# Gated attention and recurrent hybrid block with split-precision matrix products

A Trainium2 kernel in Tile, and a series of changes to it. Each change is traced through the code, then its result is given.

The kernel normalises and modulates x, computes the first K and Q chunks and V, and then runs 23 `Pair` objects, each a two-by-two block product built from seven smaller products. `run` emits at most one product per slot into the four PSUM banks `bk`, then the steps fixed to that slot by `at_slot` or `ahead`, then fillers from the three `waiting` lists. Operands are split into a high and a low part, and three matmuls per chunk restore the precision. `gate_row` builds the output gate in the background, and the recurrent gates wait until `"gate" in W`. Data order comes from the tracked accesses of each tile, from slot reuse per tag, and from the order in which the Python code emits instructions.

## The inputs

The reference program's inputs, by name, type and shape:

~~~text
x: float32 [1, 1024, 1024]
c: float32 [1, 1024]
positions: int32 [1, 1024]
w_ada: float32 [1, 1024, 3072]
b_ada: float32 [1, 3072]
norm_g: float32 [1, 1024]
w_in: float32 [1, 1024, 6656]
attn_sinks: float32 [1, 16]
conv_w: float32 [1, 4, 1024]
conv_b: float32 [1, 1024]
rg_wa: float32 [1, 4, 256, 256]
rg_ba: float32 [1, 1024]
rg_wx: float32 [1, 4, 256, 256]
rg_bx: float32 [1, 1024]
rg_lambda: float32 [1, 1024]
w_attn_proj: float32 [1, 1024, 1024]
w_rnn_proj: float32 [1, 1024, 1024]
w_out: float32 [1, 1024, 1024]
final_g: float32 [1024]
~~~

## The kernel

This version passes the check below. Parts that the changes do not touch are left out, as marked.

~~~python
import math
from contextlib import ExitStack, nullcontext
from itertools import chain
import numpy as np
import concourse.bass as bass
import concourse.tile as tile
from concourse import mybir
from concourse.masks import make_identity
from concourse._compat import with_exitstack
F32 = mybir.dt.float32
F32R = mybir.dt.float32r
U32 = mybir.dt.uint32
I32 = mybir.dt.int32
BF16 = mybir.dt.bfloat16
AF = mybir.ActivationFunctionType
ALU = mybir.AluOpType
AX = mybir.AxisListType
PSUM = bass.MemoryType.PSUM
P = 128
S = 1024
D = 1024
KC = 8
HALF = 512
NH = 16
NG = 4
EPS = 1e-6
ROT = 16
THETA = 500000.0
PK_BG, PK_BSH, PK_BSC, PK_NG, PK_CW, PK_CB, PK_BA, PK_BX, PK_LAM = (
    0, 8, 16, 24, 32, 64, 72, 80, 88)
PK_N = 96
PAD_R = 480
PAD_S = 512
# ... lines 34 to 39 left out
SL = [slice(0, HALF), slice(HALF, S)]
@with_exitstack
def tile_hybrid_block(ctx, tc, x, x_t, pk, rows, posr, posi, c_row, w_ss, w_gate, w_main, w_v,
                      w_g, w_ap, w_rp, w_out, out):
    nc = tc.nc
    V, A, G, T = nc.vector, nc.scalar, nc.gpsimd, nc.tensor
    def dma(dst, src, eng=nc.sync):
        dst, src = (a.bitcast(F32) if a.dtype == F32R else a for a in (dst, src))
        return eng.dma_start(dst, src)
# ... lines 49 to 52 left out
    def pool(st, name, bufs=1, **kw):
        return st.enter_context(tc.tile_pool(name=name, bufs=bufs, reuse_waits="tile", **kw))
    const = ctx.enter_context(tc.tile_pool(name="const", bufs=1))
    w_ctx = ExitStack()
    pad = w_ctx.enter_context(tc.tile_pool(name="pad", bufs=1, side="right"))
    pad.tile([P, PAD_R // 4], F32, name="pad_r")
    wp = w_ctx.enter_context(tc.tile_pool(name="wp", bufs=1, side="right"))
    pb_ctx = ExitStack()
    pb = pb_ctx.enter_context(tc.tile_pool(name="pb", bufs=1, space=PSUM, side="right"))
    bk = [pb.tile([P, HALF], F32, name=f"bk{i}")[:] for i in range(4)]
    psm_ctx = ExitStack()
    psm = pool(psm_ctx, "psm", bufs=2, space=PSUM)
    pk_t = const.tile([P, PK_N], F32, name="pk_t")
    ident = const.tile([P, P], F32, name="ident")
    rbig = const.tile([P, S], BF16, name="rbig")
    gate_bc = const.tile([P, 2, HALF], F32, name="gate_bc")
    wq = [const.tile([P, 2, 256], F32, name=f"wq{i}") for i in range(4)]
    def pcol(base, i):
        return pk_t[:, base + i:base + i + 1]
    def load_half(src):
        t = wp.tile([P, HALF], F32, tag="r", name="r", bufs=6)
        dma(t[:] if len(src.shape) == 2 else t[:].rearrange("p (a t) -> p a t", a=2), src)
        return t[:]
    def slot():
        return (wp.tile([P, HALF], F32R, tag="wh", name="wh", bufs=5),
                wp.tile([P, HALF], F32R, tag="wl", name="wl", bufs=5))
# ... lines 79 to 112 left out
    hba = ctx.enter_context(tc.tile_pool(name="hba", bufs=1))
    h_ctx = ExitStack()
    hb = ctx.enter_context(tc.tile_pool(name="hb", bufs=1))
    b12_ctx = ExitStack()
    b12 = b12_ctx.enter_context(tc.tile_pool(name="b12", bufs=1, side="right"))
    hh, hl, whole = [], [], {}
    for kc in range(KC):
        for lst, nm in ((hh, "hh"), (hl, "hl")):
            if kc < 4:
                a = hba.tile([P, HALF], F32R, name=f"{nm}a{kc}")
                b = b12.tile([P, HALF], F32R, name=f"{nm}b{kc}")
                lst.append([a[:], b[:]])
            else:
                a = hb.tile([P, S], F32R, name=f"{nm}{kc}")
                lst.append([a[:, SL[0]], a[:, SL[1]]])
                whole[nm, kc] = a[:]
    xx = b12_ctx.enter_context(tc.tile_pool(name="xx", bufs=1, side="right"))
    hx = h_ctx.enter_context(tc.tile_pool(name="hx", bufs=8))
    r_bc, xlast = (hx.tile([P, S], F32, tag="X", name=n_) for n_ in ("r_bc", "xlast"))
    xT = [xx.tile([P, S], F32, name=f"xT{kc}") if kc % 4 == 3 else
          hx.tile([P, S], F32, tag="X", name="xT") for kc in range(KC)]
    def mm_k(ps, w, kc, terms="hl", xh=hh, xl=hl):
        h, l = w[kc // 4]
        c0 = (kc % 4) * P
        w_h, w_l = h[:, c0:c0 + P], l[:, c0:c0 + P]
        prods = [(w_h, xh), (w_l, xh)] if "h" in terms else []
        if "l" in terms:
            prods.append((w_h, xl))
        for ww, xx in prods:
            for hf in range(2):
                mm = T.matmul(ps[hf], ww, xx[kc][hf],
                              start=(kc == 0 and ww is w_h and xx is xh),
                              stop=(kc == KC - 1 and xx is xl))
        return mm
    def new_ps():
        t = psm.tile([P, 1024], F32, tag="main", name="pmain")
        return [t[:, SL[0]], t[:, SL[1]]]
    order = ExitStack()
    ET = mybir.EngineType
# ... lines 152 to 154 left out
    with ExitStack() as st:
        sp = pool(st, "start", side="right")
        first = [tuple(sp.tile([P, HALF], F32R, name=f"{n}0{i}") for n in ("wh", "wl"))
                 for i in range(4)]
        one = sp.tile([P, P], F32, name="one")
        c_bc = sp.tile([P, D + 1], F32, name="c_bc")
        trn = sp.tile([P, 2, 64], F32, name="trn")
        csn = sp.tile([P, 3, 64], F32, name="csn")
        posr_t = sp.tile([P, 65], F32, name="posr_t")
        mods = sp.tile([P, 16], F32, name="mods")
        gsc = sp.tile([P, 8], F32, name="gsc")
        root = sp.tile([P, 1], F32, name="root")
        eps = sp.tile([P, 1], F32, name="eps")
        rr = sp.tile([P, 8], F32, name="rr")
        sp.tile([P, PAD_S // 4], F32, name="pad_s")
# ... lines 170 to 174 left out
        def load_a(kc, a):
            wa_t = sp.tile([P, D + 1], F32, tag="wada", name="wada", bufs=7)
# ... lines 177 to 179 left out
            for a in range(2):
                load_a(kc, a)
        def load_wh(i, h):
            halfw[i, h] = load_half(w_main[(0, 1, 3, 2)[i]][:, SL[h]])
        def load_xt(kc):
            dma(xT[kc][:], x_t[kc * P:(kc + 1) * P, :])
        def load_x0(i):
            t = xlast if i == 6 else sp.tile([P, D + 1], F32, tag="wada", name="xt", bufs=7)
# ... lines 188 to 204 left out
        def modulate(kc, a):
            jk = sp.tile([P, D + 1], BF16, tag="junk2", name="jk")
# ... lines 207 to 216 left out
        def tiny(name, n=64):
            return sp.tile([P, n], F32, name=name)
        def square(i):
            junk = sp.tile([P, D], BF16, tag="junk", name="junk")
            A.activation(junk[:], xt[i], AF.Square, accum_out=rr[:, i:i + 1])
        def square_v(i):
            jk = sp.tile([P, D + 1], BF16, tag="junk2", name="jk")
# ... lines 224 to 324 left out
        def turn(kc, hf):
            for j in range(4):
                T.transpose(raw[kc][:, j * P:(j + 1) * P],
                            xt[4 * hf + j][:, kc * P:(kc + 1) * P], ident[:])
        def spread(hf, ps):
            for j in range(4):
                T.transpose(ps[:, j * P:(j + 1) * P],
# ... lines 332 to 335 left out
        def high(kc, hf):
            A.activation(hh[kc][hf], xT[kc][:, SL[hf]] if kc else raw[0], AF.Identity,
                         scale=gsc[:, kc:kc + 1], bias=mods[:, kc:kc + 1])
        def affine(kc, hf=None):
            dst = xT[kc][:] if hf is None else xT[kc][:, SL[hf]]
            A.activation(dst, dst if hf is None else raw[0], AF.Identity,
# ... lines 342 to 431 left out
        for kc in range(1, KC):
# ... lines 433 to 458 left out
            if kc == 1:
                for hf in range(2):
                    terms_of(kc, hf, range(4), "h")
            elif kc < KC - 1:
                for k, terms in ((1, "l"), (2, "h")) if kc == 2 else ((kc, "h"), (kc - 1, "l")):
                    for w, ps in starts:
                        mm_k(ps, w, k, terms=terms)
            else:
                last = [starts[i] for i in (3, 2, 0, 1)]
                for w, ps in last:
                    mm_k(ps, w, kc, terms="h")
                for w, ps in last:
                    for k in (kc - 1, kc):
                        mm_k(ps, w, k, terms="l")
            if kc in (5, 6, 7):
                for i in ((0,), (1,), (2, 3))[kc - 5]:
# ... lines 475 to 479 left out
    nh = dict((i, hn.tile([P, S], F32R, name=f"nh{i}")) for i in (7, 6, 5, 4, 3, 2, 1, 0))
# ... lines 481 to 486 left out
    def differences(i):
        b11, b12_ = xT[i][:, SL[0]], xT[i][:, SL[1]]
        b21, b22 = xT[i + 4][:, SL[0]], xT[i + 4][:, SL[1]]
        V.tensor_tensor(out=b11, in0=b11, in1=b12_, op=ALU.subtract)
        V.tensor_tensor(out=b12_, in0=b12_, in1=b22, op=ALU.subtract)
        V.tensor_tensor(out=b22, in0=b22, in1=b11, op=ALU.add)
        V.tensor_tensor(out=b21, in0=b21, in1=b22, op=ALU.subtract)
    def operand(t):
        A.copy(nh[t][:], xT[t][:])
    def operand_low(t):
        nl[t] = hx.tile([P, S], F32R, tag="X", name="nl")
        V.tensor_tensor(out=nl[t][:], in0=xT[t][:], in1=f32(nh[t][:]), op=ALU.subtract)
        one, two = ((nh[t][:, s_], nl[t][:, s_]) for s_ in SL)
        for lst, o in ((NT1, one), (NT3, two)) if t < 4 else ((NT4, one), (T2, two)):
            lst.append(o)
    W = {}
    rope_ctx = ExitStack()
    rpp = pool(rope_ctx, "rope")
    ctab = rpp.tile([P, S], F32, name="ctab")
    stab = rpp.tile([64, S], F32, name="stab")
    G.memset(ctab[64:128, :], 1.0)
    W["mgt"] = const.tile([P, P], U32, name="mgt")
    mf = rpp.tile([P, HALF], F32, tag="rh", name="mf", bufs=2)[:, :P]
# ... lines 510 to 517 left out
    def blk(w=HALF):
        return stp.tile([P, HALF], F32, tag="c", name="c", bufs=5)[:, :w]
    def rope_a(src, th, dst):
        t = {}
        def f1():
            t["sw"], t["ra"] = blk(), blk()
            V.tensor_tensor(out=t["ra"], in0=src(), in1=ctab[:, SL[th]], op=ALU.mult)
            A.copy(t["sw"][0:32, :], src()[32:64, :])
            A.copy(t["sw"][32:64, :], src()[0:32, :])
        def f2():
            sw = t["sw"][0:64, :]
            V.tensor_tensor(out=sw, in0=sw, in1=stab[:, SL[th]], op=ALU.mult)
            V.tensor_tensor(out=t["ra"][0:64, :], in0=t["ra"][0:64, :], in1=sw, op=ALU.add)
        return [("AD", 1.16, 0.69, f1), ("D", 0, 1.38, f2)] + rope_b(
            lambda: t["ra"], th, dst, 0)
    def rope_b(src, th, dst, r0=P):
        t = {}
        def f1():
            t["h"] = rpp.tile([P, HALF], F32R, tag="rh", name="rhi", bufs=2)
            A.copy(t["h"][:], src())
        def f2():
            t["l"] = rpp.tile([P, HALF], F32R, tag="rl", name="rlo", bufs=2)
            V.tensor_tensor(out=t["l"][:], in0=src(), in1=f32(t["h"][:]), op=ALU.subtract)
            dma(dst[r0:r0 + P, SL[th]], t["h"][:])
            dma(dst[r0 + 2 * P:r0 + 3 * P, SL[th]], t["l"][:])
        return [("A", 0.62, 0, f1), ("D", 0, 0.69, f2)]
# ... lines 544 to 553 left out
    fixed = {}
    waiting = [], [], []
    def background(d):
        for n, todo in enumerate(waiting * 3):
            while todo and callable(todo[0]) and todo[0]():
                todo.pop(0)
# ... lines 560 to 563 left out
            if (not a or max(Load.act, Load.pe) + a <= end) and (
                    not v or max(Load.dve, Load.pe) + v <= end):
                for st_ in todo.pop(0):
                    put(st_)
    def slots(d):
        t = []
        def f():
            t.append(W["slot"])
            return W["slot"] >= t[0] + d
        return f
    def at_slot(t, *steps):
        for i, st_ in enumerate(steps):
            for one in st_ if isinstance(st_, list) else [st_]:
                fixed.setdefault(t + i, []).append(one)
    def ahead(t, *steps):
        for i, st_ in enumerate(steps):
            fixed.setdefault(t + i, [])[:0] = st_ if isinstance(st_, list) else [st_]
    SLOT, GATE = 2.75, 5.5
    ROOMY = (59, 63), (117, 124)
    def product(ps, w, b, first=True):
        h, l = w
        for kc in range(4):
            c = slice(kc * P, (kc + 1) * P)
            for i, (ww, xx_) in enumerate(((h, 0), (l, 0), (h, 1))):
                W["pe"] = T.matmul(ps, ww[:, c], b[kc][xx_],
                                   start=(first and kc == 0 and i == 0),
                                   stop=(kc == 3 and i == 2), skip_group_check=not first)
    class Pair:
        def __init__(self, c, sinks, scale=1.0):
            self.c, self.sinks, self.scale = c, sinks, scale
        def place(self, s, par, last, put_):
            b1, b2, b3 = bk[0], bk[1 + par], bk[3]
            R, O, sc = {}, {}, self.scale
            self.ops, self.banks = O, (b1, b2, b3, bk[2 - par])
            def load(n):
                i, j = int(n[1]) - 1, int(n[2]) - 1
                return "S", 0, 0, lambda: R.__setitem__(
                    n, load_half(w_main[self.c + i][:, SL[j]]))
            def tsum(dst, a, b, op):
                def f():
                    R[dst] = wp.tile([P, HALF], F32, tag="ws", name="ws", bufs=3)[:]
                    V.tensor_tensor(out=R[dst], in0=R[a], in1=R[b], op=op)
                return "D", 0, 0.69, f
            def hi(n):
                def f1():
                    O[n] = slot()
                    cast(O[n], R[n], sc)
                return "A", 0.62, 0, f1
            def lo(n):
                return "D", 0, 0.69, lambda: rest(O[n], R[n], sc)
            SUB, ADD = ALU.subtract, ALU.add
            at_slot(s - 6, [load("A11"), load("A21")], load("A22"), load("A12"))
            put_(s - 2, [hi("A11"), tsum("S1", "A21", "A22", ADD)],
                 [hi("S1"), lo("A11"), tsum("S2", "S1", "A11", SUB)],
                 [lo("S1"), tsum("S3", "A21", "A11", SUB)],
                 hi("S2"),
                 [hi("A12"), lo("S2"), tsum("S4", "S2", "A12", SUB)],
                 [hi("S4"), lo("A12")], [hi("S3"), lo("S4")], lo("S3"))
            at_slot(s + (5 if last else 7), hi("A22"), lo("A22"))
            T_ = {}
            def keep(n, src):
                def f():
                    T_[n] = stp.tile([P, HALF], F32, tag=n, name=n)
                    A.copy(T_[n][:], src)
                return "A", 0.58, 0, f
            at_slot(s + 1, ("A", 0.58, 0, lambda: A.copy(b1, b2)))
            at_slot(s + 2, keep("p5", b3))
            at_slot(s + 4, keep("u2", b2))
            at_slot(s + 5, *self.sinks["C11"](lambda: b1))
            def join(out_, n, a, b):
                def f():
                    T_[n] = out_()
                    V.tensor_tensor(out=T_[n], in0=a(), in1=b(), op=SUB)
                return "D", 0, 0.69, f
            d12, k12 = self.sinks["C12"]
            d22, k22 = self.sinks["C22"]
            at_slot(s + 6, join(d12, "C12", lambda: T_["u2"][:], lambda: b3),
                    *k12(lambda: T_["C12"]))
            at_slot(s + 7, join(d22, "C22", lambda: b2, lambda: T_["p5"][:]),
                    *k22(lambda: T_["C22"]))
            if last:
                def add():
                    V.tensor_tensor(out=T_["u2"][:], in0=T_["u2"][:], in1=self.banks[3], op=ADD)
                at_slot(s + 7, keep("u2", b2), ("D", 0, 0.69, add),
                        *self.sinks["C21"](lambda: T_["u2"][:]))
            else:
                at_slot(s + self.sinks.get("late", 10), *self.sinks["C21"](lambda: b2))
# ... lines 651 to 664 left out
    def tanh_sinks(dst, silu):
        def steps(j, th):
            def sink(s):
                t = {}
                def f1():
                    t["t"] = blk()
                    A.activation(t["t"], s(), AF.Tanh, scale=0.5)
                    if not silu:
                        dma(dst[j][:, SL[th]], t["t"], G if "att" in W else nc.sync)
                def f2():
                    V.scalar_tensor_tensor(out=t["t"], in0=t["t"], scalar=1.0, in1=s(),
                                           op0=ALU.add, op1=ALU.mult)
                    store(dst[j][:, SL[th]], t["t"])
                return [("A", 0.62, 0, f1)] + ([("D", 0, 0.69, f2)] if silu else [])
            return sink
        return {"C11": steps(0, 0), "C12": (blk, steps(0, 1)), "C21": steps(1, 0),
                "C22": (blk, steps(1, 1))}
    def place(pairs):
        for i, p in enumerate(pairs):
            p.place(7 * i, (i + len(pairs) + 1) % 2, i == len(pairs) - 1,
                    ahead if i and pairs[i - 1] in Q else at_slot)
    def run(pairs, extra):
        n = len(pairs)
        for t in range(-6, 7 * n + 14):
            i, k = divmod(t, 7)
            q = {0: (0, "A11", B11, 1, True), 1: (0, "S1", NT1, 2, True),
                 2: (-1, "A22", NT4, 1, False), 3: (0, "S2", T2, 1, False),
                 4: (0, "A12", B21, 0, False), 5: (0, "S4", B22, 2, False),
                 6: (0, "S3", NT3, 1, False)}[k]
            if t == 7 * n:
                q = -1, "A22", NT4, 3, True
            d = 0.0
            if 0 <= i + q[0] < n and t <= 7 * n:
                d = extra()
                p = pairs[i + q[0]]
                product(p.banks[q[3]], p.ops[q[1]], q[2], q[4])
                d += SLOT
            W["slot"] = t
            for st_ in fixed.pop(t, ()):
                put(st_)
            if d:
                background(d)
                Load.pe += d
            if d or t > 7 * n:
                yield
# ... lines 710 to 718 left out
    def xr_sinks(hb):
        xr = {}
        def row(ic):
            if "rn" not in W:
                open_rnn()
            if ic not in xr:
                xr[ic] = W["rn"].tile([P, S], F32, tag="xa", name="xr", bufs=2)
            return xr[ic]
        def copy(ic):
            return lambda s: [("A", 0.58, 0, lambda: A.copy(row(ic)[:, SL[0]], s()))]
        def half(ic):
            return lambda: row(ic)[:, SL[1]]
        def conv(ic):
            def add(s):
                c, t = 2 * hb + ic, {}
                x_ = xr[ic]
                def base():
                    t["xc"] = W["rn"].tile([P, S], F32, tag="xc", name="xc", bufs=2)
                    A.activation(t["xc"][:], x_[:], AF.Identity,
                                 scale=pcol(PK_CW + 24, c), bias=pcol(PK_CB, c))
                def tap(k):
                    o = t["xc"][:, 3 - k:]
                    V.scalar_tensor_tensor(out=o, in0=x_[:, :S - 3 + k],
                                           scalar=pcol(PK_CW + 8 * k, c), in1=o,
                                           op0=ALU.mult, op1=ALU.add)
                def hi():
                    t["h"] = W["rn"].tile([P, S], F32R, tag="xa", name="xch", bufs=2)
                    A.copy(t["h"][:], t["xc"][:])
                def lo():
                    t["l"] = W["rn"].tile([P, S], F32R, tag="xcl", name="xcl", bufs=2)
                    V.tensor_tensor(out=t["l"][:], in0=t["xc"][:], in1=f32(t["h"][:]),
                                    op=ALU.subtract)
                    W["xc", hb, ic] = (t["h"], t["l"], t["xc"])
                taps = [("D", 0, 1.28, lambda k=k: tap(k)) for k in (2, 1, 0)]
                waiting[1].extend([lambda: c < 2 or W.get(("used", c - 2), 1e9) <= max(
                                       Load.act, Load.pe) + 0.7,
                                   [("A", 1.06, 0, base)], slots(1), *[[t_] for t_ in taps]])
                load0, split0 = gate_weights(hb, 0)
                if ic == 1:
                    waiting[1].append(load0)
                waiting[1].extend([slots(1), [("A", 1.06, 0, hi)], slots(1),
                                   [("D", 0, 1.22, lo)]])
                if ic == 1:
                    waiting[1].extend(split0 + [lambda: start_gates(hb)])
            return add
        def c12(s):
# ... lines 765 to 771 left out
    def gate_weights(hb, oc):
        t = {}
        def f0():
            t["r"] = load_half(w_g[2 * hb + oc])
        def f1():
            t["w"] = slot()
            cast(t["w"], t["r"])
        def f2():
            rest(t["w"], t["r"])
            W["gw", hb, oc] = t["w"]
            W["ready", hb, oc] = max(Load.act, Load.dve) + 0.4
        return [("S", 0, 0, f0)], [[("A", 0.62, 0, f1)], slots(1), [("D", 0, 0.69, f2)]]
# ... lines 784 to 791 left out
    def start_gates(hb):
        load1, split1 = gate_weights(hb, 1)
        c0, c1 = after_gates(hb, 0), after_gates(hb, 1)
        asks.extend([lambda: ask(hb, 0), lambda: ask(hb, 1)])
        waiting[0].extend([lambda: "gate" in W, asks[-2]])
        if hb < 3:
            one, two = [], [asks[-1]]
            for todo, steps_ in ((one, c0), (two, c1)):
                for i, step in enumerate(steps_):
                    todo.extend(step + [slots(1)])
                    if todo is one and i == 1:
                        todo.append(lambda: second(hb))
            waiting[0].extend(one + two)
        else:
            gap = [None]
            for item in ([[lambda: W.setdefault("rush", True)], c0[0], gap, c0[1],
                          [lambda: second(hb)], c0[2], c0[3], gap, c0[4], c0[5], gap, c0[6],
                          [lambda: ask(hb, 1)], c1[0], c0[7], gap, c0[8], c1[1], c0[9], c1[2],
                          c1[3], gap, c1[4], c1[5], gap, c1[6], c1[7], gap, c1[8], c1[9]]):
                waiting[0].extend([slots(1)] if item is gap else item)
        waiting[1].extend([load1, slots(2)] + split1)
        return True
    def extra():
# ... lines 815 to 820 left out
        for which in range(2):
            ps = psm.tile([P, 1024], F32, tag="main", name="pgate")
# ... lines 823 to 832 left out
        if (hb, oc) == (3, 1):
            for c in (KC - 2, KC - 1):
                W["gg", c] = W["rn"].tile([P, S], F32, tag="xcl", name="gg", bufs=2)
                dma(W["gg", c][:], sgr_d[c])
        return GATE
    def after_gates(hb, oc):
        c, t = 2 * hb + oc, {}
        def tl(n, tag=None, dt=F32):
            late = c == KC - 1 and n in ("rz", "it")
            t[n] = (W["rn"] if late else gate_pool()).tile(
                [P, S], dt, tag="xa" if late else tag or n, name=n, bufs=2 if late else 1)
            return t[n][:]
# ... lines 845 to 848 left out
        def d1():
            V.scalar_tensor_tensor(out=t["rz"][:], in0=t["rz"][:], scalar=pcol(PK_BSH, c),
                                   in1=rbig[:], op0=ALU.mult, op1=ALU.max)
        def d2():
            V.tensor_tensor(out=t["it"][:], in0=t["it"][:], in1=W["xc", hb, oc][2][:],
                            op=ALU.mult)
            W["used", c] = Load.dve
        def a3():
            A.activation(tl("th"), t["rz"][:], AF.Tanh)
        def a4():
            A.activation(tl("av"), t["rz"][:], AF.Exp, scale=-1.0)
        def a5():
            A.activation(t["rz"][:], t["av"][:], AF.Square)
        def d3():
            V.scalar_tensor_tensor(out=t["th"][:], in0=t["rz"][:], scalar=1.0, in1=t["th"][:],
                                   op0=ALU.add, op1=ALU.mult)
        def a6():
            A.activation(t["th"][:], t["th"][:], AF.Sqrt, scale=2.0 ** 20)
            A.activation(pcol(PK_BG, 0), pcol(PK_BG, 0), AF.Sigmoid)
        def d4():
            V.scalar_tensor_tensor(out=t["it"][:], in0=t["th"][:], scalar=2.0 ** -10,
                                   in1=t["it"][:], op0=ALU.mult, op1=ALU.mult)
            if hb < 3:
                dma(tl("gg", "th"), sgr_d[c])
            else:
                t["gg"] = W["gg", c]
# ... lines 875 to 891 left out
    def gate_row():
        gm = pool(gm_ctx, "gm", side="right")
        t = {}
        def load(c):
            t[c] = gm.tile([P, D], F32 if c < KC else I32, tag="stage", name="wg", bufs=2)
            dma(t[c][:], w_gate[c * P:(c + 1) * P, :] if c < KC else posi.to_broadcast([P, S]))
        def start():
            t["c"] = gm.tile([P, D], F32, name="cb")
            dma(t["c"][:], c_row.to_broadcast([P, D]))
            load(0)
            load(1)
        def step(c):
            if c == KC:
                V.tensor_scalar(out=rbig[:], in0=t[c][:], scalar1=0.0, scalar2=200.0,
                                op0=ALU.is_equal, op1=ALU.mult)
            else:
                V.scalar_tensor_tensor(out=t[c][:], in0=t[c][:], scalar=0.25, in1=t["c"][:],
                                       op0=ALU.mult, op1=ALU.mult,
                                       accum_out=gate_bc[:, 0, c:c + 1])
        def out_row():
            col = gate_bc[:, 0, 0:KC]
            V.scalar_tensor_tensor(out=col, in0=pk_t[:, PK_BG:PK_BG + KC], scalar=0.25, in1=col,
                                   op0=ALU.mult, op1=ALU.add)
            dma(gate_d.rearrange("o (p c) -> p (o c)", c=KC), col)
            W["gate"] = True
        def spare(base):
            return pk_t[:, base:base + 8]
        lam = pk_t[:, PK_LAM:PK_LAM + 8]
        def lam_a():
            u = spare(PK_BSC)
# ... lines 922 to 930 left out
        def lam_j(j):
            p_ = spare(PK_BSH)
            V.tensor_tensor(out=p_, in0=p_, in1=spare(PK_BSC), op=ALU.mult)
            V.tensor_scalar(out=p_, in0=p_, scalar1=1.0 / (2 * j + 1), scalar2=None, op0=ALU.add)
        def lam_1():
            p_, w = spare(PK_BSH), spare(PK_NG)
            V.tensor_tensor(out=p_, in0=p_, in1=w, op=ALU.mult)
            V.tensor_scalar(out=w, in0=lam, scalar1=-8.0, scalar2=0.0, op0=ALU.mult, op1=ALU.max)
            V.scalar_tensor_tensor(out=p_, in0=p_, scalar=16.0, in1=w, op0=ALU.mult,
                                   op1=ALU.add)
        waiting[2].extend([slots(4), [("S", 0, 0, start)], slots(3)])
        todo = [[("A", 1.5, 0, lam_a)], [("D", 0, 1.0, lam_0)]]
        todo += [[("D", 0, 1.05, lambda j=j: [lam_j(j - i) for i in range(3)])]
                 for j in (8, 5, 2)]
        todo += [[("D", 0, 0.6, lam_1)]]
        for c in range(KC + 1):
            waiting[2].append([("D", 0, 1.28, lambda c=c: step(c))])
            if c + 2 <= KC:
                waiting[2].extend([slots(1), [("S", 0, 0, lambda c=c: load(c + 2))]])
            waiting[2].extend(todo[c:c + 1] or [slots(1)])
        waiting[2].extend([[("D", 0, 0.1, out_row)], slots(6),
                           [("S", 0, 0, lambda: dma(
                               gate_bc[:].rearrange("p a t -> p (a t)"),
                               gate_d.to_broadcast([P, D])))]])
        for kc in range(4):
            for q in range(2):
                waiting[2].extend(out_weights(kc, slice(q * 256, q * 256 + 256)))
    def idle():
        t = W["slot"]
        return (t < 80 and (not waiting[0] or waiting[0][0] in asks)) or (
            any(a <= t < b for a, b in ROOMY) and Load.dve <= Load.pe + 3.6)
    def out_weights(kc, cols):
        t1, t2, t3, t4 = wq
        b11, b12, b21, b22 = [t[:, i, :] for t in (t1, t2) for i in range(2)]
        nt1, nt3, t2_, nt4 = [t[:, i, :] for t in (t3, t4) for i in range(2)]
        TT, SUB = V.tensor_tensor, ALU.subtract
        def load():
            for t, k in ((t1, kc), (t2, kc + 4)):
                dma(t[:], w_out[k * P:(k + 1) * P, :].rearrange(
                    "p (a t) -> p a t", a=2)[:, :, cols], G)
# ... lines 971 to 985 left out
    def v_prep(g):
        t = {}
        vpp = W["vpp"]
        def f0():
            t["v"] = vpp.tile([P, 8, 64], F32, tag="v32", name="v32")
            dma(t["v"][:], v_d[:, :, g, :])
        def f1():
            t["d"] = vpp.tile([P, 8, 64], F32, tag="d32", name="d32")
            V.tensor_tensor(out=t["d"][:, 1:8, :], in0=t["v"][:, 1:8, :],
                            in1=t["v"][:, 0:7, :], op=ALU.subtract)
            V.tensor_copy(t["d"][:, 0, :], t["v"][:, 0, :])
        def f2():
            for n_ in ("vs", "dv"):
                t[n_] = vpp.tile([P, 8, P], F32R, tag=n_, name=n_)
            A.copy(t["vs"][:, :, 0:64], t["v"][:])
            A.copy(t["dv"][:, :, 0:64], t["d"][:])
        def f3():
            for n_, d_, dst in (("v", "vs", vs_d), ("d", "dv", dv_d)):
                V.tensor_tensor(out=t[d_][:, :, 64:128], in0=t[n_][:],
                                in1=f32(t[d_][:, :, 0:64]), op=ALU.subtract)
                dma(dst[g], t[d_][:])
        waiting[1].extend(([] if g else [slots(4)]) + [
                           [("S", 0, 0, f0)], slots(4), [("D", 0, 0.85, f1)],
                           [("A", 1.24, 0, f2)], [("D", 0, 1.38, f3)]])
    at_ctx, psx_ctx = ExitStack(), ExitStack()
    at = psx = None
    U = {}
    def open_attn():
# ... lines 1014 to 1017 left out
        W["sink"] = at.tile([P, NH], F32, name="sink")
        fill_sink = sink(0)
        load_kq(0)
        dma(W["sink"][:], rows[0:1, D:D + NH].to_broadcast([P, NH]))
        fill_sink()
        load_kq(1)
        load_v(0)
    def load_kq(m):
        g, t0 = m // 4, (m % 4) * 256
        ks = at.tile([P, 2, 384], F32R, tag="ks", name="ks", bufs=2)
        kv = k_d.rearrange("(b a r j) t -> j (a r) b t", b=2, a=2, r=32, j=4)[g]
        lo = P if t0 == 0 else 0
        for rep in range(2):
            dma(ks[rep * 64:(rep + 1) * 64, :, lo:], kv[:, :, t0 - P + lo:t0 + 256])
        qs = at.tile([P, 4, 256], F32R, tag="qs", name="qs", bufs=2)
        dma(qs[:], q_d[g].rearrange("(a j) t -> a j t", j=4)[:, :, t0:t0 + 256])
        U["kq", m] = ks, qs
    def load_v(m):
        g, n0 = m // 4, (m % 4) * 2
        vs = at.tile([P, 2, P], F32R, tag="vs", name="vs", bufs=2)
        dv = at.tile([P, 2, P], F32R, tag="dv", name="dv", bufs=2)
        dma(dv[:], dv_d[g][:, n0:n0 + 2, :], G)
        lo = 0 if n0 else 1
        dma(vs[:, lo:, :], vs_d[g][:, n0 - 1 + lo:n0 + 1, :], G)
        U["v", m] = vs, dv
    def sink(u):
        px = at.tile([P, 4, P + 1], F32, tag="p", name="p", bufs=3)
        U["p", u] = px, at.tile([P, 2, 4], F32, tag="small", name="small", bufs=4)
        gs = slice(u // 8 * 4, u // 8 * 4 + 4)
        return lambda: G.tensor_copy(px[:, :, P:P + 1], W["sink"][:, gs].unsqueeze(2))
    def scores(u):
# ... lines 1049 to 1052 left out
        s_full = psx.tile([P, 1024], F32, tag="s", name="s_ps")
# ... lines 1054 to 1086 left out
    def transposed(u):
        px = U.pop(("s", u))[1]
        pt = psx.tile([P, 4, P], F32, tag="t", name="pt")
# ... lines 1090 to 1092 left out
    def split_a(u):
        phc = at.tile([P, 4, P], F32R, tag="phc", name="phc")
        A.copy(phc[:], U["t", u][0][:])
        U["t", u].append(phc)
    def split_d(u):
        pt, phc = U.pop(("t", u))
        plc = at.tile([P, 4, P], F32R, tag="plc", name="plc")
        V.tensor_tensor(out=plc[:], in0=pt[:], in1=f32(phc[:]), op=ALU.subtract)
        U["m", u] = phc, plc
    def masks(u):
        phc, plc = U["m", u]
        ms = []
        if u % 8:
            for s_, tag in ((phc, "phm"), (plc, "plm")):
                d_ = at.tile([P, 4, P], F32R, tag=tag, name=tag)
# ... lines 1108 to 1112 left out
    def values(u):
# ... lines 1114 to 1118 left out
        pv = psx.tile([P, 4 * P], F32, tag="v", name="pv")
# ... lines 1120 to 1125 left out
    def join_a(u):
        pvv = U["pv", u][0]
        ob = at.tile([P, 2, P], F32, tag="ob", name="ob")
# ... lines 1129 to 1131 left out
    def join_d(u):
        g, n = u // 8, u % 8
        pvv, ob = U.pop(("pv", u))
        if n % 2 == 0:
            W["yq"] = at.tile([P, 2, 256], F32, tag="yq", name="yq", bufs=3)
# ... lines 1137 to 1148 left out
        def f1():
            O[e, i] = slot()
            cast(O[e, i], R[e][i])
# ... lines 1152 to 1159 left out
    def load_y(c):
# ... lines 1161 to 1169 left out
        else:
            h_, l_ = (W["yp"].tile([P, S], F32R, tag="Y", name=n_)[:] for n_ in ("yh", "yl"))
# ... lines 1172 to 1175 left out
    def rp_steps():
# ... lines 1177 to 1179 left out
        rp_acc.extend(psr.tile([P, S], F32, name=f"rp{i}") for i in range(2))
# ... lines 1181 to 1187 left out
        def finish(c):
            def f():
                flush()
                t = W["tout"].tile([P, S], F32, tag="rp", name="rp32")
# ... lines 1192 to 1215 left out
    AH, AL = [], []
    def a_alloc():
        for g in range(NG):
            for lst, nm in ((AH, "ah"), (AL, "al")):
                if lst is AL and g == 3:
                    t = [W["hpool"].tile([P, HALF], F32R, name="al6", bufs=1)]
                    t += [wp.tile([P, HALF], F32R, tag="ws", name="al7", bufs=3)
                          for i in range(3)]
                    lst.append([[t[2 * a + i][:] for i in range(2)] for a in range(2)])
                else:
                    t = W["hpool"].tile([P, 2, S], F32R, tag="H", name=nm)
# ... lines 1227 to 1235 left out
        def f1():
            gq = U.pop(("gq", m))
            V.tensor_tensor(out=y[:], in0=y[:], in1=gq, op=ALU.mult)
        def f2():
            if not AH:
                a_alloc()
            A.copy(U["ah", g][:, :, t0:t0 + 256], y[:])
# ... lines 1243 to 1252 left out
    C_GA, C_XR, C_GR, C_MA, C_MR = 10, 18, 26, 34, 42
    MA = [Pair(C_MA + 2 * g, tanh_sinks(sma_d[2 * g:2 * g + 2], False)) for g in range(NG)]
    MR = [Pair(C_MR + 2 * g, tanh_sinks(smr_d[2 * g:2 * g + 2], False)) for g in range(NG)]
    GA = [Pair(C_GA + 2 * g, tanh_sinks(ga_d[g], True)) for g in range(NG)]
    GR = [Pair(C_GR + 2 * g, tanh_sinks(sgr_d[2 * g:2 * g + 2], True)) for g in range(NG)]
    XR = [Pair(C_XR + 2 * h, xr_sinks(h)) for h in range(4)]
    Q = [None] + [Pair(2 + 2 * g, rope_q(g), 0.125) for g in range(1, NG)]
    pairs = [MA[0], Q[1], Q[2], MA[1], Q[3], XR[0], GR[0], GA[0], XR[1], GR[1], GA[1], GR[2], XR[2],
             GA[2], GA[3], GR[3], XR[3], MA[2], MA[3]] + MR
    N_ATT = 1
    def v_product(ps, th):
        for kc, i in [(kc, i) for j in range(2) for kc in range(KC) for i in (j, j + 2)]:
            o = ps[i // 2][:, (i % 2) * 256:(i % 2) * 256 + 256]
            ts_ = slice(i * P, (i + 1) * P)
            wh, wl = wv[kc // 2]
            cols = slice((kc % 2) * 256, (kc % 2) * 256 + 256)
            T.matmul(o, hh[kc][th][:, ts_], wh[:, cols], start=(kc == 0), stop=False)
            T.matmul(o, hh[kc][th][:, ts_], wl[:, cols], start=False, stop=False)
            T.matmul(o, hl[kc][th][:, ts_], wh[:, cols], start=False, stop=(kc == KC - 1))
    def v_store(ps, th):
        for i in range(2):
            vv = rpp.tile([P, HALF], F32, tag="rl" if th else "rh", name="vv", bufs=2)
            A.copy(vv[:], ps[i])
            dma(v_d[:, th * 4 + 2 * i:th * 4 + 2 * i + 2].rearrange("p n g c -> p n (g c)"),
                vv[:].rearrange("p (n c) -> p n c", n=2))
    def begin(*slots_):
        for t in slots_:
            for st_ in fixed.pop(t, ()):
                put(st_)
    place(pairs)
    begin(-6, -5, -4)
    kept = [blk(), blk()]
    for hf in range(2):
        A.copy(kept[hf], starts[3][1][hf])
    differences(0)
    late = [rope_b(lambda hf=hf: starts[2][1][hf], hf, q_d[0]) for hf in range(2)]
    for hf in range(2):
        late[hf][0][3]()
    operand(0)
    for hf in range(2):
        late[hf][1][3]()
    differences(1)
    v_product(bk[:2], 0)
    operand(1)
    differences(2)
    operand(2)
    differences(3)
    operand(3)
    begin(-2)
    for t in range(4):
        operand_low(t)
    v_product(bk[2:], 1)
    v_store(bk[:2], 0)
    T.matmul(bk[0], hh[0][0][:, 0:P], hh[0][0], start=True, stop=True)
    for t in range(4, KC):
        operand(t)
    begin(-1)
    operand_low(4)
    operand_low(5)
    begin(0)
    operand_low(6)
    operand_low(7)
    v_store(bk[2:], 1)
    b12_ctx.close()
    Load.act = Load.dve = 0.0
    for hf in range(2):
        at_slot(1 + 2 * hf, *rope_a(lambda hf=hf: kept[hf], hf, q_d[0]))
    for hf in range(2):
        at_slot(5 + 2 * hf, *rope_b(lambda hf=hf: starts[1][1][hf], hf, k_d))
        at_slot(9 + 2 * hf, *rope_a(lambda hf=hf: starts[0][1][hf], hf, k_d))
    gate_row()
    W["vpp"] = pool(rope_ctx, "vp", side="right")
    for g in range(NG):
        v_prep(g)
    steps = run(pairs, extra)
    for _ in range(7 * (len(pairs) - N_ATT) - 4):
        next(steps)
    while any(waiting[:2]):
        next(steps)
    rn_ctx.close()
    open_attn()
    W["att"] = True
    while W["slot"] < 7 * (len(pairs) - N_ATT) + 1:
        next(steps)
        flush()
    rest_out = [g for g in waiting[2] if not callable(g)]
    waiting[2].clear()
    def outs(n):
        for _ in range(min(n, len(rest_out))):
# ... lines 1342 to 1357 left out
    KEEP = 2
# ... lines 1359 to 1427 left out
    def new_ps():
        turn[0] += 1
        return rp_acc[turn[0] // 2 % 2] if turn[0] % 2 else psy.tile(
# ... lines 1431 to 1434 left out
    TT = V.tensor_tensor
    ADD, SUB, MUL = ALU.add, ALU.subtract, ALU.mult
# ... lines 1437 to 1440 left out
    def merge_loads(c):
        mt[c] = (ypool.tile([P, S], F32, tag="Y", name="m") if c < 4 else
                 tpool.tile([P, S], F32, tag="m", name="m", bufs=4))
        dma(mt[c][:], tr_d[c])
        sr[c] = tpool.tile([P, S], F32, tag="sr", name="smr", bufs=1)
        dma(sr[c][:], smr_d[c])
    def merge_load2(c):
        ss[c] = tpool.tile([P, S], F32, tag="ss", name="sma", bufs=2)
# ... lines 1449 to 1462 left out
    SUM = {"S1": (4, 1), "NS4": (4, 0), "S2": (0, 0), "NS3": (0, 1)}
# ... lines 1464 to 1470 left out
    def prep_sum(n, j):
        t = hpool.tile([P, 2, S], F32R, tag="H", name="sum")
# ... lines 1473 to 1479 left out
    PH = ["A11", "A12", "S1", "NS4", "S2", "NS3", "A22"]
    RT = ["B11", "B21", "NT1", "B22", "T2", "NT3", "NT4"]
    PART = {"B11": 0, "NT1": 1, "NT3": 2, "B21": 3, "B22": 4, "T2": 5, "NT4": 6}
    wr, right_op = {}, {}
    def prep_right(n, src=None):
        kc = n % 4
        if src is None:
# ... lines 1487 to 1492 left out
    def load_wr(n):
        wr[n] = hpool.tile([P, 4, HALF], F32, tag="H", name="wr")
# ... lines 1495 to 1497 left out
    def load_x1(i, tag, bufs):
        x1.append(tpool.tile([P, D], F32, tag=tag, name="xo", bufs=bufs))
        dma(x1[i][:], x[i * P:(i + 1) * P, :])
# ... lines 1501 to 1554 left out
    bo = [pso.tile([P, HALF], F32, name=f"bo{i}")[:] for i in range(8)]
# ... lines 1556 to 1558 left out
    def left_of(p, kc):
# ... lines 1560 to 1563 left out
        return left_op[n, kc]
    def products(p, kc, i, dst=None, sl=slice(0, HALF), new=None):
        h, l = left_of(p, kc)
        wh_, wl_ = right_op[4 * p + kc]
# ... lines 1568 to 1575 left out
    jk = wp.tile([P, HALF], F32, tag="r", name="jk", bufs=6)
    def load_x2(i):
        rows_ = slice((4 + i) * P, (5 + i) * P)
        if i < 2:
            t = tpool.tile([P, D], F32, tag="gate" if i else "sr", name="xo", bufs=1)
            dma(t[:], x[rows_, :])
            x2[i] = t[:, SL[0]], t[:, SL[1]]
        else:
            x2[i] = [load_half(x[rows_, t]) for t in SL]
    def square(ap, acc, w=HALF):
        A.activation(jk[:, :w], ap, AF.Square, accum_out=acc)
    def small():
        return wp.tile([P, HALF], F32, tag="ws", name="fst", bufs=3)
# ... lines 1589 to 1615 left out
    for n in range(24):
# ... lines 1617 to 1619 left out
        if n == 0:
            naturals(7)
            for i in range(4):
                load_x1(i, "ss" if i > 1 else "xo", 2)
            fg_bc = W["tout"].tile([P, S], F32, tag="rp", name="fg_bc")
            dma(fg_bc[:], rows[0:1, 0:D].to_broadcast([P, D]))
        if n == 3:
            for i in range(4):
                A.copy(b1[i], b2[i])
# ... lines 1629 to 1704 left out
def _main_cols():
    cols = []
    r1 = list(range(0, 32))
    r2 = list(range(32, 64))
    def quad(base):
        for rr in (r1, r2):
            cols.extend(base + 64 * j + d for d in rr for j in range(4))
    quad(1024)
    for g in range(4):
        quad(256 * g)
    cols.extend(range(1536, 1536 + 5 * 1024))
    return np.array(cols)
def _chunks(w):
    k, n = w.shape
    return np.ascontiguousarray(
        w.reshape(k // 128, 128, n // 128, 128).transpose(2, 1, 0, 3).reshape(n // 128, 128, k))
def _pc(v):
    return np.asarray(v).reshape(-1, 128).T
def arrange(inputs):
# ... lines 1724 to 1728 left out
    a = {}
    a["x"] = np.ascontiguousarray(i["x"][0])
    a["x_t"] = np.ascontiguousarray(i["x"][0].T)
    a["pk"] = np.ascontiguousarray(np.concatenate(
        [b_ada[2048:].reshape(P, KC), _pc(b_ada[:1024]), _pc(b_ada[1024:2048]), _pc(i["norm_g"][0])]
        + [_pc(cw[k]) for k in range(4)]
        + [_pc(i["conv_b"][0]), _pc(i["rg_ba"][0]), _pc(i["rg_bx"][0]), _pc(i["rg_lambda"][0])],
        axis=1))
    a["rows"] = np.concatenate([i["final_g"], i["attn_sinks"][0]])[None, :]
    pos = i["positions"][0]
    f = (np.float32(THETA) ** (-np.arange(0, ROT, 2, dtype=np.float32) / np.float32(ROT)))
    posr = np.broadcast_to(pos.reshape(1, 16, 64), (8, 16, 64)).reshape(128, 64)
    a["posr"] = np.concatenate([np.ascontiguousarray(posr).view(np.float32),
                                np.repeat(f.astype(np.float32), 16)[:, None]], axis=1)
    a["posi"] = np.ascontiguousarray(pos[None, :])
    a["c_row"] = np.ascontiguousarray(i["c"])
    a["w_ss"] = np.ascontiguousarray(
        np.concatenate([w_ada[:, :2048], b_ada[None, :2048]]).T)
    a["w_gate"] = np.ascontiguousarray(
        w_ada[:, 2048:].T.reshape(P, KC, D).transpose(1, 0, 2).reshape(D, D))
    a["w_main"] = _chunks(w_in[:, _main_cols()])
    a["w_v"] = np.ascontiguousarray(
        w_in[:, 1280:1536].reshape(2, 4, 128, 256).transpose(0, 2, 1, 3).reshape(2, 128, 1024))
    wg = np.stack([i["rg_wa"][0], i["rg_wx"][0]], axis=1)
    a["w_g"] = np.ascontiguousarray(
        wg.reshape(4, 2, 2, 128, 2, 128).transpose(0, 4, 3, 1, 2, 5).reshape(8, 128, 512))
    a["w_ap"] = _chunks(i["w_attn_proj"][0])
# ... lines 1756 to 1758 left out
def kernel(**inputs):
# ... lines 1760 to 1764 left out
    args = [nc.dram_tensor(n, a.shape, mybir.dt.from_np(a.dtype), kind="ExternalInput").ap()
            for n, a in arrays.items()]
    o = nc.dram_tensor("out", (S, D), F32, kind="ExternalOutput").ap()
# ... lines 1768 to 1772 left out
~~~

## The check

Each version is built for the chip and then run in the instruction-level simulator with its race detector on. The run must end, and the outputs must be finite and agree with the reference within bounds. A version can fail by a data race (a PSUM bank conflict among them), a semaphore race, a deadlock, NaN or inf, wrong values, a read of memory that it has not written, or a refusal by the build. The simulator fills memory that was never written with NaN and refuses most reads of bytes that still belong to an earlier tile. Tile gives a tile its slot at its first write; tiles of one tag take their slots in the order in which the code first writes them, while other ready work may be reordered; a deadlock over slots is found when the kernel is built.

## Change 1, to the kernel above

~~~diff
--- before.py
+++ after.py
@@ -1283,16 +1283,16 @@
     begin(-6, -5, -4)
     kept = [blk(), blk()]
     for hf in range(2):
-        A.copy(kept[hf], starts[3][1][hf])
+        A.copy(kept[hf], starts[2][1][hf])
     differences(0)
-    late = [rope_b(lambda hf=hf: starts[2][1][hf], hf, q_d[0]) for hf in range(2)]
+    late = [rope_b(lambda hf=hf: starts[3][1][hf], hf, q_d[0]) for hf in range(2)]
     for hf in range(2):
         late[hf][0][3]()
     operand(0)
     for hf in range(2):
         late[hf][1][3]()
     differences(1)
-    v_product(bk[:2], 0)
+    v_product(bk[2:], 0)
     operand(1)
     differences(2)
     operand(2)
@@ -1301,9 +1301,8 @@
     begin(-2)
     for t in range(4):
         operand_low(t)
-    v_product(bk[2:], 1)
-    v_store(bk[:2], 0)
-    T.matmul(bk[0], hh[0][0][:, 0:P], hh[0][0], start=True, stop=True)
+    v_product(bk[:2], 1)
+    v_store(bk[2:], 0)
     for t in range(4, KC):
         operand(t)
     begin(-1)
~~~

The change swaps the starts entries that kept and late read, swaps the bank pairs of the v_product calls and the first v_store, and drops one matmul into bk[0]. Two things are to be checked: whether kept, late and each v_store read the entry or bank holding their own operand, and whether all bk[0] columns have written-bits set before product accumulates onto A.copy(b1, b2).

`_main_cols` puts dims 0 to 31 of Q group 0 in chunk 2 and dims 32 to 63 in chunk 3. `load_wh` takes chunk `(0, 1, 3, 2)[i]`, so entry 3 is chunk 2. `kept` feeds `rope_a`, which rotates and fills rows 0:128 of `q_d[0]`; it now gets entry 2, the other half, and `late` stores the half due for rotation unrotated. For V, half 0 goes to `bk[2:]` and half 1 to `bk[:2]`. `v_store(bk[2:], 0)` fits, but the last call still reads `v_store(bk[2:], 1)`. Between them `begin(-1)` and `begin(0)` emit only operand work, so blocks 4 to 7 of `v_d` become copies of blocks 0 to 3.

In `v_product`, i = 1 starts in `bk[0]` after i = 0 has finished columns 0:256. The Trainium skill's PSUM page states that such a start clears the bits of the whole 2 KiB bank, and that ScalarE writes set none. At slot 4 the `A12` product has no start, so it overwrites `A.copy(b1, b2)` in those columns. That fault comes after the bad stores of `late` and `v_store`; Q and V are already wrong.

Verdict: it gives wrong values.

Result: the version gave wrong values.

~~~text
output 0 (1, 1024, 1024): relative error 1.077e+00 (under 2e-2 is asked for); farthest at (0, 785, 345): 152.552734375 for -305.2023010253906
~~~

## Change 2, to the kernel above

~~~diff
--- before.py
+++ after.py
@@ -681,7 +681,7 @@
                 "C22": (blk, steps(1, 1))}
     def place(pairs):
         for i, p in enumerate(pairs):
-            p.place(7 * i, (i + len(pairs) + 1) % 2, i == len(pairs) - 1,
+            p.place(7 * i, (i + 1) % 2, i == len(pairs) - 1,
                     ahead if i and pairs[i - 1] in Q else at_slot)
     def run(pairs, extra):
         n = len(pairs)
@@ -750,8 +750,7 @@
                                     op=ALU.subtract)
                     W["xc", hb, ic] = (t["h"], t["l"], t["xc"])
                 taps = [("D", 0, 1.28, lambda k=k: tap(k)) for k in (2, 1, 0)]
-                waiting[1].extend([lambda: c < 2 or W.get(("used", c - 2), 1e9) <= max(
-                                       Load.act, Load.pe) + 0.7,
+                waiting[1].extend([lambda: c < 2 or ("used", c - 2) in W,
                                    [("A", 1.06, 0, base)], slots(1), *[[t_] for t_ in taps]])
                 load0, split0 = gate_weights(hb, 0)
                 if ic == 1:
@@ -852,7 +851,7 @@
         def d2():
             V.tensor_tensor(out=t["it"][:], in0=t["it"][:], in1=W["xc", hb, oc][2][:],
                             op=ALU.mult)
-            W["used", c] = Load.dve
+            W["used", c] = True
         def a3():
             A.activation(tl("th"), t["rz"][:], AF.Tanh)
         def a4():
~~~

The change flips the parity that place gives each Pair, and lets base start once W["used", c - 2] exists rather than by comparing load times. Two things are to be checked: whether the first product into bk[2] is ordered behind v_store(bk[2:], 1), and whether base writes a new xc tile only after d2 has read the one whose slot it takes.

`pairs` has 19 + 4 = 23 entries, so the old parity was i % 2 and the new one is (i + 1) % 2. Pair 0 now has `b2` = `bk[2]`. Its first product comes from `run` at t = 0, after `v_store(bk[2:], 1)` in the code. That store's `A.copy` reads `bk[2]`, so the matmul gets a wait on the read. It has start set over all 512 columns, so older bits and data there do not matter. `b1` stays `bk[0]`, and the full-width `T.matmul(bk[0], ...)` is kept. Neighbouring pairs still alternate. The last pair's extra product at t = 161 goes to `bk[1]`, which pair 21 gives up with its C21 read at 147 + 10 = 157.

Tag `xc` has two slots, so tile c takes the slot of tile c - 2. The key `("used", c - 2)` is stored only in `d2`, after its `V.tensor_tensor` is emitted; `taps`, `hi` and `lo` come earlier still. `base` is thus emitted behind every printed reader, and its first write waits for their release. `d2` needs nothing from `base` of c, so no circle arises. The dropped `Load` comparison only chose the moment.

Verdict: it passes the check.

Result: the version passed the check.

## Change 3, to the kernel above

~~~diff
--- before.py
+++ after.py
@@ -26,7 +26,7 @@
 EPS = 1e-6
 ROT = 16
 THETA = 500000.0
-PK_BG, PK_BSH, PK_BSC, PK_NG, PK_CW, PK_CB, PK_BA, PK_BX, PK_LAM = (
+PK_C, PK_BSH, PK_BSC, PK_NG, PK_CW, PK_CB, PK_BA, PK_BX, PK_LAM = (
     0, 8, 16, 24, 32, 64, 72, 80, 88)
 PK_N = 96
 PAD_R = 480
@@ -852,7 +852,7 @@
         def d2():
             V.tensor_tensor(out=t["it"][:], in0=t["it"][:], in1=W["xc", hb, oc][2][:],
                             op=ALU.mult)
-            W["used", c] = Load.dve
+            W["used", c] = True
         def a3():
             A.activation(tl("th"), t["rz"][:], AF.Tanh)
         def a4():
@@ -864,7 +864,6 @@
                                    op0=ALU.add, op1=ALU.mult)
         def a6():
             A.activation(t["th"][:], t["th"][:], AF.Sqrt, scale=2.0 ** 20)
-            A.activation(pcol(PK_BG, 0), pcol(PK_BG, 0), AF.Sigmoid)
         def d4():
             V.scalar_tensor_tensor(out=t["it"][:], in0=t["th"][:], scalar=2.0 ** -10,
                                    in1=t["it"][:], op0=ALU.mult, op1=ALU.mult)
@@ -896,23 +895,32 @@
             t[c] = gm.tile([P, D], F32 if c < KC else I32, tag="stage", name="wg", bufs=2)
             dma(t[c][:], w_gate[c * P:(c + 1) * P, :] if c < KC else posi.to_broadcast([P, S]))
         def start():
-            t["c"] = gm.tile([P, D], F32, name="cb")
-            dma(t["c"][:], c_row.to_broadcast([P, D]))
+            t["acc"] = gm.tile([P, D], F32, name="acc")
             load(0)
             load(1)
         def step(c):
             if c == KC:
                 V.tensor_scalar(out=rbig[:], in0=t[c][:], scalar1=0.0, scalar2=200.0,
                                 op0=ALU.is_equal, op1=ALU.mult)
+            elif c == 0:
+                V.tensor_scalar(out=t["acc"][:], in0=t[c][:], scalar1=pcol(PK_C, c),
+                                scalar2=None, op0=ALU.mult)
             else:
-                V.scalar_tensor_tensor(out=t[c][:], in0=t[c][:], scalar=0.25, in1=t["c"][:],
-                                       op0=ALU.mult, op1=ALU.mult,
-                                       accum_out=gate_bc[:, 0, c:c + 1])
+                V.scalar_tensor_tensor(out=t["acc"][:], in0=t[c][:], scalar=pcol(PK_C, c),
+                                       in1=t["acc"][:], op0=ALU.mult, op1=ALU.add)
+        def last():
+            psg = psm.tile([P, 1024], F32, tag="main", name="psg")
+            for hf in range(2):
+                T.matmul(psg[0:1, SL[hf]], pcol(PK_NG, 0), t["acc"][:, SL[hf]], start=True,
+                         stop=True)
+            t["ps"] = psg
+            t["row"] = gm.tile([P, D], F32, tag="stage", name="grow", bufs=2)[0:1, :]
+            dma(t["row"], rows[0:1, 0:D])
         def out_row():
-            col = gate_bc[:, 0, 0:KC]
-            V.scalar_tensor_tensor(out=col, in0=pk_t[:, PK_BG:PK_BG + KC], scalar=0.25, in1=col,
-                                   op0=ALU.mult, op1=ALU.add)
-            dma(gate_d.rearrange("o (p c) -> p (o c)", c=KC), col)
+            V.tensor_tensor(out=t["row"], in0=t["row"], in1=t["ps"][0:1, :], op=ALU.add)
+            V.tensor_scalar(out=t["row"], in0=t["row"], scalar1=0.25, scalar2=None,
+                            op0=ALU.mult)
+            dma(gate_d, t["row"])
             W["gate"] = True
         def spare(base):
             return pk_t[:, base:base + 8]
@@ -938,6 +946,7 @@
             V.tensor_scalar(out=w, in0=lam, scalar1=-8.0, scalar2=0.0, op0=ALU.mult, op1=ALU.max)
             V.scalar_tensor_tensor(out=p_, in0=p_, scalar=16.0, in1=w, op0=ALU.mult,
                                    op1=ALU.add)
+            V.memset(pcol(PK_NG, 0), 1.0)
         waiting[2].extend([slots(4), [("S", 0, 0, start)], slots(3)])
         todo = [[("A", 1.5, 0, lam_a)], [("D", 0, 1.0, lam_0)]]
         todo += [[("D", 0, 1.05, lambda j=j: [lam_j(j - i) for i in range(3)])]
@@ -948,7 +957,7 @@
             if c + 2 <= KC:
                 waiting[2].extend([slots(1), [("S", 0, 0, lambda c=c: load(c + 2))]])
             waiting[2].extend(todo[c:c + 1] or [slots(1)])
-        waiting[2].extend([[("D", 0, 0.1, out_row)], slots(6),
+        waiting[2].extend([[("N", 0, 0, last)], slots(2), [("D", 0, 2.0, out_row)], slots(4),
                            [("S", 0, 0, lambda: dma(
                                gate_bc[:].rearrange("p a t -> p (a t)"),
                                gate_d.to_broadcast([P, D])))]])
@@ -1018,7 +1027,7 @@
         W["sink"] = at.tile([P, NH], F32, name="sink")
         fill_sink = sink(0)
         load_kq(0)
-        dma(W["sink"][:], rows[0:1, D:D + NH].to_broadcast([P, NH]))
+        dma(W["sink"][:], rows[0:1, 2048:2048 + NH].to_broadcast([P, NH]))
         fill_sink()
         load_kq(1)
         load_v(0)
@@ -1622,7 +1631,7 @@
             for i in range(4):
                 load_x1(i, "ss" if i > 1 else "xo", 2)
             fg_bc = W["tout"].tile([P, S], F32, tag="rp", name="fg_bc")
-            dma(fg_bc[:], rows[0:1, 0:D].to_broadcast([P, D]))
+            dma(fg_bc[:], rows[0:1, D:2 * D].to_broadcast([P, D]))
         if n == 3:
             for i in range(4):
                 A.copy(b1[i], b2[i])
@@ -1730,11 +1739,11 @@
     a["x"] = np.ascontiguousarray(i["x"][0])
     a["x_t"] = np.ascontiguousarray(i["x"][0].T)
     a["pk"] = np.ascontiguousarray(np.concatenate(
-        [b_ada[2048:].reshape(P, KC), _pc(b_ada[:1024]), _pc(b_ada[1024:2048]), _pc(i["norm_g"][0])]
+        [_pc(i["c"][0]), _pc(b_ada[:1024]), _pc(b_ada[1024:2048]), _pc(i["norm_g"][0])]
         + [_pc(cw[k]) for k in range(4)]
         + [_pc(i["conv_b"][0]), _pc(i["rg_ba"][0]), _pc(i["rg_bx"][0]), _pc(i["rg_lambda"][0])],
         axis=1))
-    a["rows"] = np.concatenate([i["final_g"], i["attn_sinks"][0]])[None, :]
+    a["rows"] = np.concatenate([b_ada[2048:], i["final_g"], i["attn_sinks"][0]])[None, :]
     pos = i["positions"][0]
     f = (np.float32(THETA) ** (-np.arange(0, ROT, 2, dtype=np.float32) / np.float32(ROT)))
     posr = np.broadcast_to(pos.reshape(1, 16, 64), (8, 16, 64)).reshape(128, 64)
@@ -1744,8 +1753,7 @@
     a["c_row"] = np.ascontiguousarray(i["c"])
     a["w_ss"] = np.ascontiguousarray(
         np.concatenate([w_ada[:, :2048], b_ada[None, :2048]]).T)
-    a["w_gate"] = np.ascontiguousarray(
-        w_ada[:, 2048:].T.reshape(P, KC, D).transpose(1, 0, 2).reshape(D, D))
+    a["w_gate"] = np.ascontiguousarray(w_ada[:, 2048:])
     a["w_main"] = _chunks(w_in[:, _main_cols()])
     a["w_v"] = np.ascontiguousarray(
         w_in[:, 1280:1536].reshape(2, 4, 128, 256).transpose(0, 2, 1, 3).reshape(2, 128, 1024))
~~~

The change computes the gate row by scaling rows of an untransposed w_gate and summing partitions with a ones matmul, rearranges pk and rows to suit, and stores True in W["used", c]. Two things are to be checked: whether pcol(PK_NG, 0) is all ones and psg has a main slot when last runs, and whether base's comparison against that True opens only after d2 is emitted.

`todo` has six entries with `lam_1` at index 5, and `last` follows the whole loop in `waiting[2]`. `lam_1` sets `pcol(PK_NG, 0)` to 1.0 on all 128 partitions after its last use of `w`, so each matmul sums `acc` over partitions. `psm` has two `main` slots. `starts[0]` and `starts[1]` lie outside `bk`, which `v_product` fills while they are still unread. Their reads are fixed at slots 5 to 9 and 11. `waiting[2]` spends 4 + 3 + 7 + 3 = 17 slots before `last`, so those reads are emitted first. The gate requests stand behind `lambda: "gate" in W`, which `out_row` sets after reading `psg`. `a["pk"]` begins with `_pc(i["c"][0])`, `fg_bc` reads `D:2 * D`, and the sinks start at 2048, each matching the new order.

In the guard, a missing key gives 1e9 and keeps it shut. `True` compares as 1, and `Load.pe` grows by at least 2.75 per product, so 1 is soon below the sum. The key is stored after `d2` emits its read, so `base` comes behind that read, and its `xc` slot is released by it.

Verdict: it passes the check.

Result: the version passed the check.
